# A change to a kernel

A Trainium2 kernel in Tile. Each change is traced through the code before it is run; then its result is given, and at the end why.

## The inputs

From the reference program:

~~~python
D_MODEL = 2048
BATCH = 1
SEQ = 256
DEPTH = 2
CHUNK = 64
N_LEFT_CHUNKS = 8
BAND = (N_LEFT_CHUNKS + 1) * CHUNK
HEAD_DIM = 64
N_HEADS = D_MODEL // HEAD_DIM
D_FF = 4 * D_MODEL
N_A_LAYERS = DEPTH // 2
N_B_LAYERS = DEPTH - N_A_LAYERS
DECAY_LORA = 96
ICLR_LORA = 96
GATE_LORA = 256
REL_CLIP = 256
RMS_EPS = 1e-6
GN_EPS = 64e-5
kernel_name = "rwkv7_yoco_chunk_band_attn_adaln"
_drawn_inputs = setup_inputs
def setup_inputs(seed: int = 0) -> dict:
    key = jax.random.key(seed)
    ks = iter(jax.random.split(key, 64))
    D = D_MODEL
    nrm = lambda shape, s: jax.random.normal(next(ks), shape, jnp.float32) * s
    nA, nB, L = N_A_LAYERS, N_B_LAYERS, DEPTH
    return {
        "x": nrm((BATCH, SEQ, D), 1.0),
        "c": nrm((BATCH, D), 1.0),
        "w_ada": nrm((L, D, 6 * D), 0.5 * D ** -0.5),
        "b_ada": nrm((L, 6 * D), 0.01),
        "g_mix": 1.0 + nrm((L, D), 0.02),
        "g_mlp": 1.0 + nrm((L, D), 0.02),
        "w_up": nrm((L, D, D_FF), D ** -0.5),
        "w_down": nrm((L, D_FF, D), D_FF ** -0.5),
        "rwkv_mu": jax.random.uniform(next(ks), (nA, 6, D), jnp.float32),
        "rwkv_w_r": nrm((nA, D, D), D ** -0.5),
        "rwkv_w_k": nrm((nA, D, D), D ** -0.5),
        "rwkv_w_v": nrm((nA, D, D), D ** -0.5),
        "rwkv_w_o": nrm((nA, D, D), D ** -0.5),
        "rwkv_w0": -1.0 + nrm((nA, D), 0.5),
        "rwkv_w1": nrm((nA, D, DECAY_LORA), D ** -0.5),
        "rwkv_w2": nrm((nA, DECAY_LORA, D), 0.5 * DECAY_LORA ** -0.5),
        "rwkv_a0": nrm((nA, D), 0.5),
        "rwkv_a1": nrm((nA, D, ICLR_LORA), D ** -0.5),
        "rwkv_a2": nrm((nA, ICLR_LORA, D), 0.5 * ICLR_LORA ** -0.5),
        "rwkv_g1": nrm((nA, D, GATE_LORA), D ** -0.5),
        "rwkv_g2": nrm((nA, GATE_LORA, D), GATE_LORA ** -0.5),
        "rwkv_k_k": 0.85 + nrm((nA, D), 0.05),
        "rwkv_k_a": 1.0 + nrm((nA, D), 0.05),
        "rwkv_r_k": nrm((nA, N_HEADS, HEAD_DIM), 0.1),
        "rwkv_ln_w": 1.0 + nrm((nA, D), 0.02),
        "rwkv_ln_b": nrm((nA, D), 0.01),
        "attn_w_q": nrm((nB, D, D), D ** -0.5),
        "attn_w_o": nrm((nB, D, D), D ** -0.5),
        "attn_rel_bias": nrm((nB, N_HEADS, 2 * REL_CLIP + 1), 0.5),
        "w_ada_kv": nrm((D, 2 * D), 0.5 * D ** -0.5),
        "b_ada_kv": nrm((2 * D,), 0.01),
        "g_kv": 1.0 + nrm((D,), 0.02),
        "w_k_shared": nrm((D, D), D ** -0.5),
        "w_v_shared": nrm((D, D), D ** -0.5),
        "g_final": 1.0 + nrm((D,), 0.02),
    }
def setup_inputs(seed=0):
    import zlib
    import numpy as np
    out = dict(_drawn_inputs(seed))
    spreads = {}
    factors = {'g_mix': 5.607,
     'g_mlp': 8.757,
     'rwkv_k_k': 152.824,
     'rwkv_ln_w': 180.298,
     'rwkv_ln_b': 200.0,
     'b_ada_kv': 8.0,
     'g_kv': 53.864,
     'g_final': 24.487,
     'attn_rel_bias': 17.066}
    for name, (base, spread) in spreads.items():
        noise = np.random.default_rng([zlib.crc32(name.encode()), seed]).standard_normal(out[name].shape)
        drawn = base * np.exp(spread * noise) if base else spread * noise
        out[name] = __import__('jax').numpy.asarray(drawn.astype(out[name].dtype))
    for name, factor in factors.items():
        out[name] = (out[name] * factor).astype(out[name].dtype)
    return out
~~~

## The kernel

This version passes the check below. Parts that the changes do not touch are left out, as marked.

~~~python
import math
from contextlib import ExitStack, nullcontext
import numpy as np
import concourse.bacc as _bacc
import concourse.bass as bass
import concourse.tile as tile
from concourse import mybir
from concourse.bass_utils import run_bass_kernel_spmd
F32 = mybir.dt.float32
F32R = mybir.dt.float32r
AF = mybir.ActivationFunctionType
ALU = mybir.AluOpType
AX = mybir.AxisListType
P = 128
D = 2048
T = 256
KT = D // P
DFF = 8192
NQ = 2
FT = DFF // NQ // P
NPAIR = D // P
C = 64
H = C // 2
RMS_EPS = 1e-6
GN_EPS = 64e-5
SCALED = 12
TE = T + 2
HK = 8
VECS = ["g_mix0", "g_mix1", "g_mlp0", "g_mlp1", "g_kv", "g_final",
        "mu0", "mu1", "mu2", "mu3", "mu4", "mu5",
        "w0", "a0", "k_k", "k_a", "r_k", "ln_w", "ln_b"]
VI = {n: i for i, n in enumerate(VECS)}
def _constants():
    i = np.arange(C)
    parts, at = [], {}
    def put(name, a):
        a = np.asarray(a, np.float32)
        if a.shape[0] == C:
            a = np.concatenate([a, a], 0)
        at[name] = (sum(p.shape[1] for p in parts), a.shape[1])
        parts.append(a)
    put("cols", np.tile(np.array([RMS_EPS, GN_EPS, -0.5, 1.0, 1 / 32], np.float32), (P, 1)))
    put("ones", np.ones((P, P)))
    put("ident", np.eye(P))
    strict = (i[:, None] < i[None, :])
    incl = (i[:, None] <= i[None, :])
    put("ui", np.concatenate([strict, incl], 1))
    for l in range(5):
        b = 1 << l
        m = ((i[:, None] // (2 * b) == i[None, :] // (2 * b))
             & (i[:, None] % (2 * b) >= b) & (i[None, :] % (2 * b) < b))
        put(f"lev{l}", np.tile(-m.T[:H, :H].astype(np.float32), (2, 1)))
    put("eye", np.eye(C))
    put("eye_h", np.tile(np.eye(H), (2, 1)))
    p = np.arange(P)
    bones = (p[:, None] // C == p[None, :] // C).astype(np.float32)
    put("bones", bones)
    put("cen", np.eye(C) - 1 / C)
    put("reset", np.tile((np.arange(T) % C != 0).astype(np.float32), (P, 1)))
    return np.concatenate(parts, 1), at
CST, CST_AT = _constants()
QS = [slice(H * i, H * i + H) for i in range(4)]
C_RMS, C_GN, C_MHALF, C_ONE, C_32ND = range(5)
class Pair:
    EARLY = 8
    def __init__(self, body, j, v, tw, ta, tg, e01):
        self.b, self.j, self.v, self.tw, self.ta, self.tg, self.e01 = body, j, v, tw, ta, tg, e01
        self.heads = (slice(0, C), slice(C, P))
    def s(self, name="s", bufs=10):
        return self.b.pw.tile([P, T], F32, tag=name, bufs=bufs, name=name)
    def big(self, name, bufs):
        return self.b.pw.tile([P, 4, P], F32, tag=name, bufs=bufs, name=name)
    @staticmethod
    def ch(t):
        return t.rearrange("p (c t) -> p c t", t=C)
    def each(self, o, lhsT, rhs):
        for c in range(4):
            for K in self.heads:
                self.b.nc.tensor.matmul(o(c)[K], lhsT(c)[K], rhs(c)[K], start=True, stop=True)
    def tiles(self, o, lhsT, rhs, pairs):
        for c in range(4):
            for R, K in pairs:
                self.b.nc.tensor.matmul(o[QS[K], c, :], lhsT[QS[R], c, :], rhs[QS[R], c, :], start=True, stop=True,
                                        tile_position=(H * R, H * K))
    def parts(self, func, src, scale=1.0, eng=None):
        nc, pw = self.b.nc, self.b.pw
        H, L = (pw.tile([P, T], F32R, tag=n, bufs=2, name=n) for n in ("sH", "sL"))
        nc.scalar.activation(H, src, func, scale=scale)
        if func != AF.Copy:
            t = self.s("pt", 2)
            nc.scalar.activation(t, src, func, scale=scale)
            src = t
        (eng or nc.gpsimd).tensor_tensor(out=L, in0=src, in1=H, op=ALU.subtract)
        return H, L
    def head_sums(self, ps, parts):
        for i, t in enumerate(parts):
            self.b.nc.tensor.matmul(ps, self.b.bones, t, start=(i == 0), stop=(i == 1))
    def early(self):
        b, nc, j, k, r, v, s, ch = self.b, self.b.nc, self.j, self.k, self.r, self.v, self.s, self.ch
        pw, vec, cst, e01 = b.pw, b.vec, b.cst, self.e01
        lw = pw.tile([96, 2, P], F32, tag="lw", bufs=2, name="lw")
        nc.sync.dma_start(out=lw, in_=b.d["lora2"][j, :96, 0:2])
        self.lg = pw.tile([P, 2, P], F32, tag="lg", bufs=2, name="lg")
        nc.sync.dma_start(out=self.lg, in_=b.d["lora2"][j, :, 2:4])
        z = b.psm()
        nc.tensor.matmul(z[:, 0:T], lw[:, 0, :], self.tw, start=True, stop=True)
        nc.tensor.matmul(z[:, T:2 * T], lw[:, 1, :], self.ta, start=True, stop=True)
        sw, a = s(), s()
        for o, at, b0 in ((sw, 0, "w0"), (a, T, "a0")):
# ... lines 110 to 118 left out
        yield
        pss = b.psm()[:, :T]
        self.head_sums(pss, sq)
        cum = s()
        nc.vector.tensor_tensor_scan(out=cum, data0=cst("reset"), data1=sw, initial=0.0, op0=ALU.mult, op1=ALU.add)
        e0, e1 = e01[:, :, 0:C], e01[:, :, 1:C + 1]
        nc.scalar.activation(e1, ch(cum), AF.Exp, scale=-1.0)
        e2 = s()
        nc.scalar.activation(e2, cum, AF.Exp)
        self.pc = pw.tile([P, 4, 1], F32, tag="pc", bufs=3, name="pc")
        nc.gpsimd.tensor_copy(self.pc, e01[:, :, C:C + 1])
        yield
        rs, ss, rr = s(), s(), s()
# ... lines 132 to 134 left out
        nc.scalar.activation(rr, rs, AF.Square)
        km = s()
        nc.gpsimd.tensor_scalar(out=km, in0=a, scalar1=-1.0, scalar2=vec("k_a", j), op0=ALU.add, op1=ALU.mult)
        self.bh, self.kh = s("bh", 2), s("kh", 2)
        nc.gpsimd.tensor_tensor(out=self.bh, in0=a, in1=e2, op=ALU.mult)
        yield
        nc.vector.scalar_tensor_tensor(out=rr, in0=rr, scalar=-0.5, in1=ss, op0=ALU.mult, op1=ALU.mult)
        nc.vector.scalar_tensor_tensor(out=rs, in0=rr, scalar=1.5, in1=rs, op0=ALU.add, op1=ALU.mult)
        kk = s()
        nc.vector.scalar_tensor_tensor(out=kk, in0=k, scalar=vec("k_k", j), in1=rs, op0=ALU.mult, op1=ALU.mult)
        nc.vector.scalar_tensor_tensor(out=km, in0=km, scalar=1.0, in1=k, op0=ALU.add, op1=ALU.mult)
        yield
        kr = self.kr = self.big("kr", 3)
        nc.vector.tensor_tensor(out=kr[:, :, 0:C], in0=ch(kk), in1=e0, op=ALU.mult)
        nc.vector.tensor_tensor(out=self.bh, in0=self.bh, in1=kk, op=ALU.mult)
        nc.vector.tensor_tensor(out=kr[:, :, C:P], in0=ch(r), in1=e1, op=ALU.mult)
        rkp = s()
        nc.vector.scalar_tensor_tensor(out=rkp, in0=r, scalar=vec("r_k", j), in1=km, op0=ALU.mult, op1=ALU.mult)
        nc.vector.tensor_tensor(out=self.kh, in0=km, in1=e2, op=ALU.mult)
        rkp = self.parts(AF.Copy, rkp)
        yield
        bk = self.bk = pw.tile([P, 2, 4, C], F32, tag="bk", bufs=3, name="bk")
        pt = b.psm().rearrange("p (a c k) -> p a c k", a=2, c=4)
        self.each(lambda c: pt[:, 0, c, :], lambda c: ch(v)[:, c, :], lambda c: cst("cen"))
        nc.scalar.copy(bk[:, 1], pt[:, 0])
        yield
        pbn = b.psm()[:, :T]
        self.head_sums(pbn, rkp)
        nc.vector.tensor_tensor(out=v, in0=pbn, in1=v, op=ALU.mult)
        yield
    def invert(self):
        b, nc, s, ch, kr, bk, bh, kh = self.b, self.b.nc, self.s, self.ch, self.kr, self.bk, self.bh, self.kh
        cst, pp = b.cst, b.pp
        def every(name):
            return cst(name).unsqueeze(1).to_broadcast([P, 4, H])
        def half(name, bufs):
            return b.pw.tile([P, 4, H], F32, tag=name, bufs=bufs, name=name)
        ui = cst("ui").unsqueeze(1).to_broadcast([P, 4, P])
        pg = pp.tile([P, 4, P], F32, tag="gr", bufs=1, name="gr")
        self.each(lambda c: pg[:, c, :], lambda c: ch(bh)[:, c, :], lambda c: kr[:, c, :])
        da, co, u = half("da", 2), half("co", 2), half("u", 2)
        for i, K in enumerate(QS):
            n = H * (i % 2)
            nc.scalar.copy(da[K], pg[K, :, n:n + H])
        nc.gpsimd.tensor_tensor(out=u, in0=da, in1=every("lev0"), op=ALU.mult)
        for K in QS[::2]:
            nc.scalar.mul(co[K], pg[K, :, H:C], -1.0)
        ba = self.ba = self.big("ba", 2)
        nc.vector.tensor_tensor(out=u, in0=u, in1=every("eye_h"), op=ALU.add)
        nc.vector.tensor_tensor(out=ba[:, :, C:P], in0=pg[:, :, C:P], in1=ui[:, :, C:P], op=ALU.mult)
        ts = []
        for src in (bh, kh):
            t = s()
            nc.gpsimd.tensor_tensor(out=ch(t), in0=ch(src), in1=self.pc.to_broadcast([P, 4, C]), op=ALU.mult)
            ts.append(t)
        yield
        uf = self.u = b.uf[self.j % 2]
        down, up = ((0, 1), (2, 3)), ((1, 1), (3, 3))
        for l in range(1, 6):
            tt_, xs = half("tt", 1), half("xs", 1)
            nc.vector.transpose(out=tt_.rearrange("p c t -> p (c t)"), in_=u.rearrange("p c t -> p (c t)"))
            pi = pp.tile([P, 16, H], F32, tag="iv", bufs=1, name="iv")[:, 0:4, :]
            if l < 5:
                al = half("al", 2)
                nc.gpsimd.tensor_tensor(out=al, in0=da, in1=every(f"lev{l}"), op=ALU.mult)
                self.tiles(pi, al, tt_, [(i, i) for i in range(4)])
                nc.scalar.copy(xs, pi)
            else:
                self.tiles(pi, co, tt_, down)
                for i, K in enumerate(QS):
                    if i % 2:
                        nc.scalar.copy(xs[K], pi[K])
                    nc.gpsimd.tensor_copy(uf[K, :, H * (i % 2):H * (i % 2) + H], tt_[K])
            yield
            pi = pp.tile([P, 16, H], F32, tag="iv", bufs=1, name="iv")[:, 0:4, :]
            if l < 5:
                self.tiles(pi, xs, u, [(i, i) for i in range(4)])
                nc.vector.tensor_tensor(out=u, in0=u, in1=pi, op=ALU.add)
            else:
                self.tiles(pi, u, xs, up)
                for K in QS[1::2]:
                    nc.vector.tensor_copy(uf[K, :, 0:H], pi[K])
            if l == 1:
                pt = b.psm().rearrange("p (a c k) -> p a c k", a=2, c=4)
                for i, t in enumerate(ts):
                    self.each(lambda c: pt[:, i, c, :], lambda c: ch(t)[:, c, :], lambda c: cst("eye"))
                nc.scalar.copy(ba[:, :, 0:C], pt[:, 0])
                nc.scalar.copy(bk[:, 0], pt[:, 1])
            if l == 2:
                pg = pp.tile([P, 4, P], F32, tag="gr", bufs=1, name="gr")
                self.each(lambda c: pg[:, c, :], lambda c: ch(kh)[:, c, :], lambda c: kr[:, c, :])
                mk = self.mk = self.big("mk", 2)
                nc.vector.tensor_tensor(out=mk, in0=pg, in1=ui, op=ALU.mult)
            yield
    def late(self):
        b, nc, j, s, ch, v = self.b, self.b.nc, self.j, self.s, self.ch, self.v
        kr, ba, mk, bk, u, pc, heads = self.kr, self.ba, self.mk, self.bk, self.u, self.pc, self.heads
        pw, pp = b.pw, b.pp
        pyt = pp.tile([P, 2, T], F32, tag="py", bufs=1, name="py")
        py = pyt[:, 0, :]
        ra = self.big("ra", 1)
        zs = None
        for c in range(4):
            pch = pp.tile([P, 2, C], F32, tag="chn", bufs=1, name="chn")
            g = pw.tile([P, C], F32, tag="g", bufs=2, name="g")
            for K in heads:
                nc.tensor.matmul(pch[K, 0, :], mk[K, c, 0:C], bk[K, 1, c, :], start=True, stop=(c == 0))
            if c:
                for K in heads:
                    nc.tensor.matmul(pch[K, 0, :], kr[K, c, 0:C], zs[K, :], start=False, stop=True)
            nc.scalar.copy(g, pch[:, 0, :])
            if c == 0:
                pr = b.psm().rearrange("p (c k) -> p c k", c=4)
                self.each(lambda c: pr[:, c, :], lambda c: u[:, c, :], lambda c: ba[:, c, :])
                nc.scalar.mul(ra, pr, -1.0)
            yield
            if c < 3:
                for K in heads:
                    nc.tensor.matmul(pch[K, 1, :], bk[K, 0, c, :], bk[K, 1, c, :], start=True, stop=False)
                for K in heads:
                    nc.tensor.matmul(pch[K, 1, :], ra[K, c, 0:C], g[K, :], start=False, stop=True)
                zn = pw.tile([P, C], F32, tag="zs", bufs=2, name="zs")
                if c == 0:
                    nc.vector.tensor_copy(zn, pch[:, 1, :])
                else:
                    nc.vector.scalar_tensor_tensor(out=zn, in0=zs, scalar=pc[:, c, :], in1=pch[:, 1, :],
                                                   op0=ALU.mult, op1=ALU.add)
            for K in heads:
                nc.tensor.matmul(ch(py)[K, c, :], bk[K, 1, c, :], mk[K, c, C:P], start=True, stop=False)
            if c:
                for K in heads:
                    nc.tensor.matmul(ch(py)[K, c, :], zs[K, :], kr[K, c, C:P], start=False, stop=False)
            for K in heads:
                nc.tensor.matmul(ch(py)[K, c, :], g[K, :], ra[K, c, C:P], start=False, stop=True)
            if c < 3:
                zs = zn
            else:
                sq = self.parts(AF.Square, py, eng=nc.vector)
            yield
        var, pg = pyt[:, 1, :], pyt[:, 1, :]
        self.head_sums(var, sq)
        rg = s("sl", 3)
        nc.scalar.activation(rg, var, AF.Ln, scale=1.0 / C, bias=b.col(C_GN))
        nc.scalar.activation(rg, rg, AF.Exp, scale=-0.5)
        nc.vector.scalar_tensor_tensor(out=rg, in0=py, scalar=b.vec("ln_w", j), in1=rg, op0=ALU.mult, op1=ALU.mult)
        yield
        for i in range(2):
            nc.tensor.matmul(pg, self.lg[:, i, :], self.tg[:, i, :], start=(i == 0), stop=(i == 1))
        nc.vector.scalar_tensor_tensor(out=rg, in0=v, scalar=b.vec("ln_b", j), in1=rg, op0=ALU.add, op1=ALU.add)
        nc.vector.tensor_tensor(out=v, in0=pg, in1=rg, op=ALU.mult)
        yield
class Body:
    RAW_BUFS = 6
    MLP_RING = 6
    ATT_RING = 2
    W_BUFS = 3
    SLOTS = 11
    DRAIN_STEPS = (14, 14, 16)
    ADA_SLOTS = (1, 2, 4, 6, 8, 9)
    def __init__(self, ctx, tc, d):
        self.tc, self.nc, self.d, self.ctx = tc, tc.nc, d, ctx
    def cst(self, name, rows=slice(None)):
        o, n = CST_AT[name]
        return self.csts[rows, o:o + n]
    def col(self, i, rows=slice(None)):
        o, _ = CST_AT["cols"]
        return self.csts[rows, o + i:o + i + 1]
    def vec(self, name, kt=None):
        i = VI[name]
        return self.vecs[:, i, :] if kt is None else self.vecs[:, i, kt:kt + 1]
    def raw(self, src, shape=None, ring=None):
        pool, tag, bufs = ring or (self.wp, "raw", self.RAW_BUFS)
        t = pool.tile([P, HK * P], F32, tag=tag, bufs=bufs, name=tag)
        if shape is not None:
            t = t.rearrange("p (a b) -> p a b", a=shape)
        self.nc.sync.dma_start(out=t, in_=src)
        return t
    def halves(self, raw, lo=0):
        nc = self.nc
        H = self.wp.tile([P, HK, P], F32R, tag="wH", bufs=self.W_BUFS, name="wH")
        L = self.wp.tile([P, HK, P], F32R, tag="wL", bufs=self.W_BUFS, name="wL")
        Hf, Lf = (t.rearrange("p a b -> p (a b)")[:, lo:] for t in (H, L))
        raw = raw[:, lo:]
        nc.scalar.copy(Hf, raw)
        self.nhalf += 1
        eng = nc.gpsimd if self.pool_every and self.nhalf % self.pool_every == 0 else nc.vector
        eng.tensor_tensor(out=Lf, in0=raw, in1=Hf, op=ALU.subtract)
        return H, L
    def weight_part(self, src, lo, hi):
        half, at = lo // HK * HK * P, lo % HK * P
        t = self.wp.tile([P, HK * P], F32, tag="raw", bufs=self.RAW_BUFS, name="raw")
        n = at if hi == KT else 0
        self.nc.sync.dma_start(out=t[:, n:], in_=src[:, half + n:half + HK * P])
        return [self.halves(t, n)] * (KT // HK)
    def weight(self, src):
        return [self.halves(self.raw(src[:, i * HK * P:(i + 1) * HK * P])) for i in range(KT // HK)]
    def proj(self, ps, w, a, kts=(0, KT), first=True, last=True):
        nc = self.nc
        for kt in range(*kts):
            H, L = w[kt // HK]
            i = kt % HK
            nc.tensor.matmul(ps, H[:, i, :], a(kt)[:, 0, :], start=(first and kt == 0), stop=False)
            nc.tensor.matmul(ps, H[:, i, :], a(kt)[:, 1, :], start=False, stop=False)
            ins = nc.tensor.matmul(ps, L[:, i, :], a(kt)[:, 0, :], start=False, stop=(last and kt == KT - 1))
        return ins.ins
    def proj2(self, ps, w, a, kts=(0, KT), first=True, last=True):
        nc = self.nc
        for kt in range(*kts):
            H, L = w[kt // HK]
            i = kt % HK
            nc.tensor.matmul(ps, H[:, i, :], a(kt), start=(first and kt == 0), stop=False)
            ins = nc.tensor.matmul(ps[:, 0, :], L[:, i, :], a(kt)[:, 0, :], start=False,
                                   stop=(last and kt == KT - 1))
        return ins.ins
    def new_hl(self):
        return self.hp.tile([P, KT, 2, TE], F32R, tag="aHL", bufs=2, name="aHL")
    def ada_src(self, layer, part):
        if layer == "kv":
            at, w = 2 * 96 + 16 * part, self.d["w_ada_kv"]
        else:
            at, w = 96 * layer + 16 * part, self.d["w_ada"][layer]
        return w[:, part * D:(part + 1) * D], self.bada[:, at:at + KT]
    def ada_work(self, layer, part):
# ... lines 358 to 361 left out
        for half in range(KT // HK):
            self.fin(HK)
            acc = self.wp.tile([P, n_], F32, tag="acc", bufs=1, name="acc")
# ... lines 365 to 376 left out
    def ada_sum(self, acc, dst, half, bias):
        nc = self.nc
        ps = self.psm()[:, :HK]
        for n in range(HK):
            for g in range(0, P, 32):
                nc.tensor.matmul(ps[g:g + 32, n:n + 1], acc[:, n * P + g:n * P + g + 32], self.col(C_ONE),
                                 start=True, stop=True, tile_position=(0, g))
            if n == HK - 1:
                o = slice(half * HK, (half + 1) * HK)
                nc.vector.tensor_tensor(out=dst[:, o], in0=ps, in1=bias[:, o], op=ALU.add)
            yield
    def fin(self, n):
        for _ in range(n):
            next(self.fins, None)
    def ada_all(self):
        for layer, part in [(0, 2), (0, 4), (0, 3), (0, 5), ("kv", 1), ("kv", 0),
                            (1, 1), (1, 0), (1, 2), (1, 4), (1, 3), (1, 5)]:
            yield from self.ada_work(layer, part)
            self.ada_done.add((layer, part))
    def mark(self):
        dve = self.nc.vector.engine
        self.after = next(i for i in reversed(self.nc.cur_bb.bb.instructions) if i.engine == dve)
    def ada(self, n=1):
        with self.tc.issue_after(self.after) if self.after is not None else nullcontext():
            for _ in range(n):
                next(self.adas, None)
    def last_pe(self):
        pe = self.nc.tensor.engine
        return next(i for i in reversed(self.nc.cur_bb.bb.instructions) if i.engine == pe)
    def ada_need(self, *keys):
        while not all(k in self.ada_done for k in keys):
            next(self.adas, None)
        self.fin(HK)
    def gain(self, g, key):
        t = self.gains[g] = self.gp.tile([P, KT], F32, name=f"gain_{g}")
        self.nc.vector.scalar_tensor_tensor(out=t, in0=self.mods[key], scalar=1.0, in1=self.vec(g),
                                            op0=ALU.add, op1=ALU.mult)
        return t
    def ss_reset(self):
        self.ss = self.np.tile([P, T], F32, tag="ss", bufs=1, name="ss")
    def ss_add(self, x, n, eng=None):
        nc = self.nc
        if n == 0:
            nc.scalar.activation(self.ss, x, AF.Square)
        else:
            sq = self.scr[:, n % 2, :]
            nc.scalar.activation(sq, x, AF.Square)
            (eng or nc.gpsimd).tensor_tensor(out=self.ss, in0=self.ss, in1=sq, op=ALU.add)
    def rstd(self, ps=None):
        nc = self.nc
        if ps is None:
            ps = self.psm()[:, :T]
            nc.tensor.matmul(ps, self.cst("ones"), self.ss, start=True, stop=True)
        v, u = (self.scr[:, i, :] for i in (2, 3))
        nc.vector.tensor_scalar(out=v, in0=ps, scalar1=1.0 / D, scalar2=RMS_EPS, op0=ALU.mult, op1=ALU.add)
        y = self.np.tile([P, T], F32, tag="rstd", bufs=1, name="rstd")
# ... lines 433 to 438 left out
    def scaled(self, hl, n, x, gain):
        nc = self.nc
        H, L = hl[:, n, 0, 0:T], hl[:, n, 1, 0:T]
        g = gain[:, n:n + 1]
        nc.scalar.activation(H, x, AF.Copy, scale=g)
        nc.vector.scalar_tensor_tensor(out=L, in0=x, scalar=g, in1=H, op0=ALU.mult, op1=ALU.subtract)
    def normed(self, hl, g, rstd, gain, sh):
        nc = self.nc
        ns = range(4 * g, 4 * g + 4)
        t = self.scr
        nc.vector.tensor_tensor(out=t, in0=self.x[:, 4 * g:4 * g + 4, :],
                                in1=rstd.unsqueeze(1).to_broadcast([P, 4, T]), op=ALU.mult)
        for i, n in enumerate(ns):
            for o in (hl[:, n, 0, 0:T], t[:, i, :]):
                nc.scalar.activation(o, t[:, i, :], AF.Identity, scale=gain[:, n:n + 1], bias=sh[:, n:n + 1])
        nc.vector.tensor_tensor(out=hl[:, 4 * g:4 * g + 4, 1, 0:T], in0=t, in1=hl[:, 4 * g:4 * g + 4, 0, 0:T],
                                op=ALU.subtract)
    def shift_col(self, hl, sh):
        nc = self.nc
        H, L = hl[:, :, 0, :], hl[:, :, 1, :]
        s = sh.unsqueeze(2).to_broadcast([P, KT, TE - T])
        nc.scalar.copy(H[:, :, T:TE], s)
        nc.vector.tensor_tensor(out=L[:, :, T:TE], in0=s, in1=H[:, :, T:TE], op=ALU.subtract)
    def split(self, hl, n, src, eng=None):
        nc = self.nc
        H, L = hl[:, n, 0, 0:T], hl[:, n, 1, 0:T]
        nc.scalar.copy(H, src)
        (eng or nc.vector).tensor_tensor(out=L, in0=src, in1=H, op=ALU.subtract)
    def run(self):
        nc, tc, d = self.nc, self.tc, self.d
        ctx = self.ctx
        gp = self.gp = ctx.enter_context(tc.tile_pool(name="gp", bufs=1))
        self.wp = ctx.enter_context(tc.tile_pool(name="wp", bufs=2))
        nc.scalar.preload_act_table_set("natural_log_exp_and_others")
        self.hp = ctx.enter_context(tc.tile_pool(name="hp", bufs=2))
        self.csts = gp.tile([P, CST.shape[1]], F32, name="csts")
        self.vecs = gp.tile([P, len(VECS), KT], F32, name="vecs")
        self.bada = gp.tile([P, 2 * 96 + 32], F32, name="bada")
        self.ct = gp.tile([P, KT], F32, name="ct")
        nc.scalar.dma_start(out=self.ct, in_=d["c"])
        self.mods, self.gains = {}, {}
        for layer in (0, 1, "kv"):
            for part in range(2 if layer == "kv" else 6):
                self.mods[(layer, part)] = gp.tile([P, KT], F32, name=f"mod_{layer}_{part}")
        self.nhalf, self.pool_every = 0, 0
        self.after = None
        self.lazy, self.fins, self.ada_ring = False, iter(()), None
        self.ada_done = set()
        self.adas = self.ada_all()
        sv, sp = ExitStack(), ExitStack()
        v = self.layer_a(sv, sp)
        with ExitStack() as st:
            self.np = st.enter_context(tc.tile_pool(name="npl", bufs=1, side="right", reuse_waits="tile"))
            xp = st.enter_context(tc.tile_pool(name="xp", bufs=1, side="right", reuse_waits="tile"))
            self.scr = self.np.tile([P, 4, T], F32, name="scr")
            self.x = xp.tile([P, KT, T], F32, name="x")
# ... lines 495 to 500 left out
            with ExitStack() as s2:
                pp = s2.enter_context(tc.tile_pool(name="ps_m0", bufs=2, space=bass.MemoryType.PSUM, reuse_waits="tile"))
                self.psm = lambda: pp.tile([P, 512], F32, tag="m", bufs=2, name="m")
                hkv = self.mlp(s2, pp, 0, hl, (0, 3), "g_kv", ("kv", 1), ("kv", 0))
            with ExitStack() as s2:
                pp = s2.enter_context(tc.tile_pool(name="ps_at", bufs=2, space=bass.MemoryType.PSUM, reuse_waits="tile"))
                self.psm = lambda: pp.tile([P, 512], F32, tag="m", bufs=1, name="m")
# ... lines 508 to 510 left out
            with ExitStack() as s2:
                pp = s2.enter_context(tc.tile_pool(name="ps_m1", bufs=2, space=bass.MemoryType.PSUM, reuse_waits="tile"))
                self.psm = lambda: pp.tile([P, 512], F32, tag="m", bufs=2, name="m")
                self.mlp(s2, pp, 1, hl, (1, 3), None, None, None)
                r = self.rstd()
                for lo in range(0, KT, 4):
                    x = self.x[:, lo:lo + 4, :]
                    nc.vector.tensor_tensor(out=x, in0=x, in1=r.unsqueeze(1).to_broadcast([P, 4, T]), op=ALU.mult)
                    (nc.scalar if lo % 8 else nc.sync).dma_start(out=d["out"][:, lo:lo + 4, :], in_=x)
    def layer_a(self, st, sp):
        nc, tc, d = self.nc, self.tc, self.d
        pa = st.enter_context(tc.tile_pool(name="pa", bufs=1))
        v = pa.tile([P, KT, T], F32, name="v")
        tw = pa.tile([96, T], F32, name="tw")
        ta = pa.tile([96, T], F32, name="ta")
        tg = pa.tile([P, 2, T], F32, name="tg")
        with ExitStack() as s1:
            pp = s1.enter_context(tc.tile_pool(name="ps_a", bufs=2, space=bass.MemoryType.PSUM))
            self.psm = lambda: pp.tile([P, 512], F32, tag="m", bufs=1, name="m")
            s2 = s1.enter_context(ExitStack())
            ph = s2.enter_context(tc.tile_pool(name="ph", bufs=1))
            s3 = s2.enter_context(ExitStack())
            pb = self.np = s3.enter_context(tc.tile_pool(name="pb", bufs=1))
            self.scr = pb.tile([P, 4, T], F32, name="scr")
            h = ph.tile([P, KT, T + 1], F32, name="h")
            first = CST_AT["ident"][0]
            for q in range(4):
                nc.sync.dma_start(out=h[:, 4 * q:4 * q + 4, 1:T + 1], in_=d["x"][:, 4 * q:4 * q + 4, :])
            nc.scalar.dma_start(out=self.csts[:, :first], in_=d["cst"][:, :first])
            nc.scalar.dma_start(out=self.bada, in_=d["b_ada"])
            nc.scalar.dma_start(out=self.vecs, in_=d["vecs"])
            crep = pb.tile([P, KT, 32], F32, name="crep")
            nc.vector.tensor_copy(crep, self.ct.unsqueeze(2).to_broadcast([P, KT, 32]))
            nc.vector.memset(h[:, :, 0:1], 0.0)
            gain = self.gp.tile([P, KT], F32, name="gain_g_mix0")
            def ada_load(m):
                raws = {}
                for part in (1, 0):
                    for a in range(KT // HK):
                        raw = raws[part, a] = pb.tile([P, HK, P], F32, tag="rawa", bufs=6, name="rawa")
                        nc.sync.dma_start(out=raw, in_=d["w_ada0"][m, part, a])
                return raws
            def ada_products(m):
                raws = ada_load(m) if m else raws0
                ps = self.psm().rearrange("p (i n) -> p i n", i=4)
                for part in (1, 0):
                    for kt in range(KT):
                        g = 32 * (kt % 4)
                        nc.tensor.matmul(ps[g:g + 32, part, :], crep[:, kt, :], raws[part, kt // HK][:, kt % HK, :],
                                         start=(part == 1 and kt < 4), stop=(part == 0 and kt >= KT - 4),
                                         tile_position=(0, g))
                t = pb.tile([P, 2, P], F32, tag="adat", bufs=1, name="adat")
                nc.scalar.copy(t, ps[:, 0:2, :])
                return ps[:, 2, :], t
            def ada_vectors(m, sums):
                ps, t = sums
                for part in range(2):
                    for g in range(0, P, 32):
                        nc.tensor.matmul(ps[g:g + 32, part:part + 1], t[:, part, g:g + 32], self.col(C_32ND),
                                         start=True, stop=True, tile_position=(0, g))
                o = slice(m, m + 1)
                for part in (1, 0):
                    bias = self.ada_src(0, part)[1]
# ... lines 574 to 578 left out
            pss = pp.tile([P, 2, T], F32, tag="t", bufs=1, name="t")[:, 0, :]
            for n in range(KT):
# ... lines 581 to 583 left out
                else:
                    nc.scalar.activation(sq, x, AF.Square)
                nc.tensor.matmul(pss, self.cst("ones"), sq, start=(n == 0), stop=(n == KT - 1))
            ada_vectors(0, ada_products(0))
            r = self.rstd(pss)
            def diff(n):
                xx = ph.tile([P, T], F32, tag="xx", bufs=2, name="xx")
                (nc.gpsimd if n > 1 else nc.vector).tensor_tensor(out=xx, in0=h[:, n, 0:T], in1=h[:, n, 1:T + 1],
                                                                  op=ALU.subtract)
                return xx
            def behind():
                return tc.issue_after(self.last_pe())
            def mixed(m, n, xx):
                t = ph.tile([P, T], F32, tag="mix", bufs=4, name="mix")
                nc.vector.scalar_tensor_tensor(out=t, in0=xx, scalar=self.vec(f"mu{m}", n),
                                               in1=h[:, n, 1:T + 1], op0=ALU.mult, op1=ALU.add)
                return t
            xv, xk = self.new_hl(), self.new_hl()
            pv = [pp.tile([P, 2, T], F32, tag=f"v{i}", bufs=1, name=f"v{i}") for i in range(4)]
            pl = [pp.tile([P, 2, T], F32, tag=f"l{i}", bufs=1, name=f"l{i}") for i in range(2)]
            def v_part_weight(n):
                return self.halves(self.raw(d["w_v"][n // 4, n % 4])) if n < KT else None
            def v_part(g, i, tag="t"):
                H, L = self.v_next
                ps = pp.tile([P, 2, T], F32, tag=tag, bufs=1, name="t")
                for k in range(2):
                    for kt in range(4):
                        j = 2 * kt + k
                        a, b = (xv[:, 4 * g + kt, i, 0:T] for i in range(2))
                        nc.tensor.matmul(ps[:, k, :], H[:, j, :], a, start=(j == 0), stop=False)
                        nc.tensor.matmul(ps[:, k, :], H[:, j, :], b, start=False, stop=False)
                        nc.tensor.matmul(ps[:, k, :], L[:, j, :], a, start=False, stop=(j == 7))
# ... lines 616 to 621 left out
            for n in range(KT):
                lw = pb.tile([P, 448], F32, tag="lw1", bufs=3, name="lw1")
# ... lines 624 to 637 left out
                H, L = self.halves(raw)
# ... lines 639 to 681 left out
        with ExitStack() as s1:
            pw = self.pw = s1.enter_context(tc.tile_pool(name="pw", bufs=1, reuse_waits="tile"))
            pp = self.pp = sp.enter_context(tc.tile_pool(name="ps_b", bufs=1, space=bass.MemoryType.PSUM,
                                                         reuse_waits="tile"))
            self.psm = lambda: pp.tile([P, 512], F32, tag="ms", bufs=2, name="ms")
            e01 = [pw.tile([P, 4, C + 1], F32, name=f"e01_{i}") for i in range(2)]
            self.bones = pw.tile([P, P], F32R, name="bones")
            self.uf = [pw.tile([P, 4, C], F32, name=f"uf_{i}") for i in range(2)]
# ... lines 690 to 694 left out
            def proj_steps(pr):
                for dst, hl in (("k", xk), ("r", xr)):
# ... lines 697 to 699 left out
                    ps = pp.tile([P, 2, T], F32, tag="pj", bufs=2, name="pj")
                    for kt in range(KT):
                        self.proj2(ps, w, lambda kt: hl[:, kt, :, 0:T], (kt, kt + 1))
                        if kt == KT - 1:
                            t = pw.tile([P, T], F32, tag=dst, bufs=2, name=dst)
# ... lines 705 to 708 left out
            def out_steps():
# ... lines 710 to 712 left out
                for n, lo, hi in todo + [(n, 0, HK) for n in range(4, 8)]:
                    if n % 2 == 0 and lo == 0:
                        tag = ("pj", "pj", "gr", "iv")[n // 2]
                        ps = pp.tile([P, 2 * T], F32, tag=tag, bufs=1 + (tag == "pj"), name="o")
# ... lines 717 to 755 left out
    def out_proj(self, pp, wname, hl, gate, g, sc, sh, begun=()):
# ... lines 757 to 761 left out
        for n0 in range(0, KT, 2):
            sums = []
            self.mark()
            for n in (n0, n0 + 1):
# ... lines 766 to 772 left out
                else:
                    ps = pp.tile([P, 2, T], F32, tag="pj", bufs=2, name="pj")
# ... lines 775 to 790 left out
    def mlp(self, st, pp, layer, hl, up_sh, g, sc, sh):
        nc, tc, d = self.nc, self.tc, self.d
        hp = st.enter_context(tc.tile_pool(name=f"hid{layer}", bufs=1, reuse_waits="tile"))
# ... lines 794 to 796 left out
        for q in range(NQ):
            hid = []
            for f in range(FT):
# ... lines 800 to 802 left out
                ps = pp.tile([P, 2, T], F32, tag="pj", bufs=3, name="pj")
                t = hp.tile([P, T], F32, tag="t", bufs=2, name="t")
# ... lines 805 to 817 left out
                if f < FT - KT:
                    h = hp.tile([P, 2, T], F32R, tag="hHL", bufs=FT - KT + 1, name="hHL")
# ... lines 820 to 839 left out
            for n in range(KT):
                self.mark()
                ps = pp.tile([P, 2, T], F32, tag="pj", bufs=3, name="pj")
# ... lines 843 to 865 left out
    def ada_tick(self, layer):
        self.nticks = getattr(self, "nticks", 0) + 1
        self.ada(2 if self.nticks % 2 == 0 else 1)
    def attention(self, st, pp, hkv):
        nc, tc, d = self.nc, self.tc, self.d
        pk = st.enter_context(tc.tile_pool(name="pat", bufs=1, reuse_waits="tile"))
        self.ada_ring = (pk, "rawt", self.ATT_RING)
        ks = pk.tile([P, KT, T], F32, name="ks")
        vt = pk.tile([P, KT, 2, P], F32, name="vt")
        full = self.new_hl()
        def project(wsrc, hl, dst, ada, between=()):
            between = iter(between)
            self.mark()
            w = self.weight(wsrc)
            ps = pp.tile([P, 2, T], F32, tag="pj", bufs=2, name="pj")
            for kt in range(0, KT, 4):
                ins = self.proj2(ps, w, lambda kt: hl[:, kt, :, 0:T], (kt, kt + 4))
                with tc.issue_after(ins):
                    next(between, lambda: None)()
            nc.scalar.copy(dst, ps[:, 0, :])
            nc.vector.tensor_tensor(out=dst, in0=ps[:, 1, :], in1=dst, op=ALU.add)
            self.ada(ada)
        self.ada_need((1, 1), (1, 0))
        gain = self.gain("g_mix1", (1, 1))
        for j in range(KT):
            if j < SCALED:
                self.mark()
                w = self.weight(d["w_k_shared"][j])
                ps = pp.tile([P, 2, T], F32, tag="pj", bufs=2, name="pj").rearrange("p i t -> p (i t)")
# ... lines 895 to 897 left out
                b = pk.tile([P, 1], F32, tag="b", bufs=2, name="b")
# ... lines 899 to 911 left out
        def token_major(j, t):
            pt = self.psm().rearrange("p (a b) -> p a b", b=P)
            for tt in range(2):
                nc.tensor.transpose(pt[:, tt, :], t[:, tt * P:(tt + 1) * P], self.cst("ident"))
            nc.scalar.copy(vt[:, j, :, :], pt[:, 0:2, :])
        none = lambda: None
        turn = none
        for j in range(KT):
            t = pk.tile([P, T], F32, tag="vf", bufs=2, name="vf")
# ... lines 921 to 926 left out
        def scores(j, q):
            out = []
            for hd in range(2):
                K = slice(C * hd, C * hd + C)
                bias = pk.tile([P, 384], F32, tag="bias", bufs=4, name="bias")
# ... lines 932 to 934 left out
                S = pp.tile([P, 512], F32, tag="S", bufs=2, name="S")
                nc.tensor.matmul(S[:, 0:P], q[K, 0:P], ks[K, j, 0:P], start=True, stop=True)
                nc.tensor.matmul(S[:, P:384], q[K, P:T], ks[K, j, :], start=True, stop=True)
                s = pk.tile([P, 384], F32, tag="s", bufs=4, name="s")
                nc.vector.scalar_tensor_tensor(out=s, in0=S[:, 0:384], scalar=C ** -0.5, in1=bias,
                                               op0=ALU.mult, op1=ALU.add)
                m = pk.tile([P, 4], F32, tag="mx", bufs=4, name="mx")
# ... lines 942 to 951 left out
        def weighted(j, probs):
            po = pp.tile([P, T], F32, tag="po", bufs=1, name="po")
            sTs = []
            for s in probs:
                pT = pp.tile([P, 512], F32, tag="pT", bufs=2, name="pT")
                for i in range(3):
                    nc.tensor.transpose(pT[:, i * P:(i + 1) * P], s[:, i * P:(i + 1) * P], self.cst("ident"))
                sT = pk.tile([P, 384], F32, tag="sT", bufs=2, name="sT")
# ... lines 960 to 962 left out
            for hd, sT in enumerate(sTs):
                K = slice(C * hd, C * hd + C)
# ... lines 965 to 969 left out
        for j in range(KT + 2):
            last = weighted(j - 2, probs.pop(j - 2)) if j >= 2 else iter(())
            def score():
                if 0 < j <= KT:
                    probs[j - 1] = scores(j - 1, qs.pop(j - 1))
            step = lambda: next(last, None)
            if j < KT:
                qs[j] = pk.tile([P, T], F32, tag="q", bufs=3, name="q")
# ... lines 978 to 982 left out
def _cols(a):
    return np.ascontiguousarray(np.asarray(a).reshape(-1, KT, P).transpose(2, 0, 1))
def _pack(w):
    w = np.asarray(w)
    kb, nb = w.shape[0] // D, w.shape[1] // P
    w = w.reshape(kb, KT, P, nb, P).transpose(0, 3, 2, 1, 4)
    return np.ascontiguousarray(w).reshape(kb * nb, P, D)
# ... lines 990 to 1031 left out
def build(arrays):
    nc = _bacc.Bacc("TRN2", target_bir_lowering=False, num_devices=1)
    d = {n: nc.dram_tensor(n, a.shape, F32, kind="ExternalInput").ap() for n, a in arrays.items()}
    d["out"] = nc.dram_tensor("out", (P, KT, T), F32, kind="ExternalOutput").ap()
    with tile.TileContext(nc) as tc, ExitStack() as ctx:
        Body(ctx, tc, d).run()
    if not nc.is_finalized():
        nc.finalize()
    return nc
def kernel(**inputs):
    arrays = _arrange(**inputs)
    nc = build(arrays)
    r = run_bass_kernel_spmd(nc, [arrays], core_ids=[0])
    out = np.asarray(r.results[0]["out"])
    return out.transpose(1, 0, 2).reshape(D, T).T[None].copy()
~~~

## The check

Each version is built for the chip and then run in the instruction-level simulator with its race detector on. The run must end, and the outputs must be finite and agree with the reference within bounds. A version can fail by a data race, a semaphore race, a deadlock, NaN or inf, wrong values, a read of memory that it has not written, or a refusal by the build. The simulator fills memory that was never written with NaN and refuses most reads of bytes that still belong to an earlier tile. Tile gives a tile its slot at its first write; tiles of one tag take their slots in the order in which the code first writes them, while other ready work may be reordered; a deadlock over slots is found when the kernel is built.

## Change 1, to the kernel above

~~~diff
--- before.py
+++ after.py
@@ -65,7 +65,8 @@
     EARLY = 8
     def __init__(self, body, j, v, tw, ta, tg, e01):
         self.b, self.j, self.v, self.tw, self.ta, self.tg, self.e01 = body, j, v, tw, ta, tg, e01
-        self.heads = (slice(0, C), slice(C, P))
+        A, B = slice(0, C), slice(C, P)
+        self.heads = ((0, A, B), (1, B, A))
     def s(self, name="s", bufs=10):
         return self.b.pw.tile([P, T], F32, tag=name, bufs=bufs, name=name)
     def big(self, name, bufs):
@@ -73,10 +74,8 @@
     @staticmethod
     def ch(t):
         return t.rearrange("p (c t) -> p c t", t=C)
-    def each(self, o, lhsT, rhs):
-        for c in range(4):
-            for K in self.heads:
-                self.b.nc.tensor.matmul(o(c)[K], lhsT(c)[K], rhs(c)[K], start=True, stop=True)
+    def block(self, i, c):
+        return self.bkh[self.heads[i][1], c, i:i + 2, :].rearrange("p a t -> p (a t)")
     def tiles(self, o, lhsT, rhs, pairs):
         for c in range(4):
             for R, K in pairs:
@@ -135,8 +134,11 @@
         nc.scalar.activation(rr, rs, AF.Square)
         km = s()
         nc.gpsimd.tensor_scalar(out=km, in0=a, scalar1=-1.0, scalar2=vec("k_a", j), op0=ALU.add, op1=ALU.mult)
-        self.bh, self.kh = s("bh", 2), s("kh", 2)
-        nc.gpsimd.tensor_tensor(out=self.bh, in0=a, in1=e2, op=ALU.mult)
+        bh = s()
+        nc.gpsimd.tensor_tensor(out=bh, in0=a, in1=e2, op=ALU.mult)
+        self.dg = pw.tile([P, 4, C], F32, tag="dg", bufs=1, name="dg")
+        nc.gpsimd.tensor_tensor(out=self.dg, in0=cst("eye").unsqueeze(1).to_broadcast([P, 4, C]),
+                                in1=self.pc.to_broadcast([P, 4, C]), op=ALU.mult)
         yield
         nc.vector.scalar_tensor_tensor(out=rr, in0=rr, scalar=-0.5, in1=ss, op0=ALU.mult, op1=ALU.mult)
         nc.vector.scalar_tensor_tensor(out=rs, in0=rr, scalar=1.5, in1=rs, op0=ALU.add, op1=ALU.mult)
@@ -146,47 +148,52 @@
         yield
         kr = self.kr = self.big("kr", 3)
         nc.vector.tensor_tensor(out=kr[:, :, 0:C], in0=ch(kk), in1=e0, op=ALU.mult)
-        nc.vector.tensor_tensor(out=self.bh, in0=self.bh, in1=kk, op=ALU.mult)
+        bkh = self.bkh = pw.tile([P, 4, 3, C], F32, tag="bkh", bufs=1, name="bkh")
+        nc.vector.tensor_tensor(out=bkh[:, :, 1, :], in0=ch(bh), in1=ch(kk), op=ALU.mult)
         nc.vector.tensor_tensor(out=kr[:, :, C:P], in0=ch(r), in1=e1, op=ALU.mult)
         rkp = s()
         nc.vector.scalar_tensor_tensor(out=rkp, in0=r, scalar=vec("r_k", j), in1=km, op0=ALU.mult, op1=ALU.mult)
-        nc.vector.tensor_tensor(out=self.kh, in0=km, in1=e2, op=ALU.mult)
+        nc.vector.tensor_tensor(out=bkh[:, :, 0, :], in0=ch(km), in1=ch(e2), op=ALU.mult)
+        nc.scalar.copy(bkh[C:P, :, 2, :], bkh[C:P, :, 0, :])
         rkp = self.parts(AF.Copy, rkp)
         yield
-        bk = self.bk = pw.tile([P, 2, 4, C], F32, tag="bk", bufs=3, name="bk")
-        pt = b.psm().rearrange("p (a c k) -> p a c k", a=2, c=4)
-        self.each(lambda c: pt[:, 0, c, :], lambda c: ch(v)[:, c, :], lambda c: cst("cen"))
-        nc.scalar.copy(bk[:, 1], pt[:, 0])
+        G = self.G = pw.tile([P, 2, 4, C], F32, tag="G", bufs=2, name="G")
+        pt = b.psm().rearrange("p (a c k) -> p a c k", a=2, c=4)[:, 0]
+        for c in range(4):
+            for i, K, S in self.heads:
+                nc.tensor.matmul(pt[K, c, :], ch(v)[K, c, :], cst("cen")[K], start=True, stop=True)
+        for i, K, S in self.heads:
+            nc.scalar.copy(G[K, i], pt[K])
         yield
         pbn = b.psm()[:, :T]
         self.head_sums(pbn, rkp)
         nc.vector.tensor_tensor(out=v, in0=pbn, in1=v, op=ALU.mult)
         yield
     def invert(self):
-        b, nc, s, ch, kr, bk, bh, kh = self.b, self.b.nc, self.s, self.ch, self.kr, self.bk, self.bh, self.kh
+        b, nc, s, ch, kr = self.b, self.b.nc, self.s, self.ch, self.kr
         cst, pp = b.cst, b.pp
         def every(name):
             return cst(name).unsqueeze(1).to_broadcast([P, 4, H])
         def half(name, bufs):
             return b.pw.tile([P, 4, H], F32, tag=name, bufs=bufs, name=name)
         ui = cst("ui").unsqueeze(1).to_broadcast([P, 4, P])
-        pg = pp.tile([P, 4, P], F32, tag="gr", bufs=1, name="gr")
-        self.each(lambda c: pg[:, c, :], lambda c: ch(bh)[:, c, :], lambda c: kr[:, c, :])
+        X = self.X = b.pw.tile([P, 2, 4, 3, C], F32, tag="X", bufs=2, name="X")
+        pg = [pp.tile([P, 4, P], F32, tag="gr", bufs=1, name="gr"), b.psm().rearrange("p (c k) -> p c k", c=4)]
+        for c in range(4):
+            for i, K, S in self.heads:
+                nc.tensor.matmul(pg[i][:, c, :], self.block(i, c), kr[K, c, :], start=True, stop=True)
         da, co, u = half("da", 2), half("co", 2), half("u", 2)
         for i, K in enumerate(QS):
             n = H * (i % 2)
-            nc.scalar.copy(da[K], pg[K, :, n:n + H])
+            nc.scalar.copy(da[K], pg[1 - i // 2][K, :, n:n + H])
         nc.gpsimd.tensor_tensor(out=u, in0=da, in1=every("lev0"), op=ALU.mult)
-        for K in QS[::2]:
-            nc.scalar.mul(co[K], pg[K, :, H:C], -1.0)
-        ba = self.ba = self.big("ba", 2)
+        for i in range(2):
+            K = QS[2 * i]
+            nc.scalar.mul(co[K], pg[1 - i][K, :, H:C], -1.0)
         nc.vector.tensor_tensor(out=u, in0=u, in1=every("eye_h"), op=ALU.add)
-        nc.vector.tensor_tensor(out=ba[:, :, C:P], in0=pg[:, :, C:P], in1=ui[:, :, C:P], op=ALU.mult)
-        ts = []
-        for src in (bh, kh):
-            t = s()
-            nc.gpsimd.tensor_tensor(out=ch(t), in0=ch(src), in1=self.pc.to_broadcast([P, 4, C]), op=ALU.mult)
-            ts.append(t)
+        for i in range(2):
+            nc.vector.tensor_tensor(out=X[:, i, :, 0:2, :].rearrange("p c a t -> p c (a t)"), in0=pg[i], in1=ui,
+                                    op=ALU.mult)
         yield
         uf = self.u = b.uf[self.j % 2]
         down, up = ((0, 1), (2, 3)), ((1, 1), (3, 3))
@@ -213,59 +220,56 @@
             else:
                 self.tiles(pi, u, xs, up)
                 for K in QS[1::2]:
-                    nc.vector.tensor_copy(uf[K, :, 0:H], pi[K])
+                    nc.scalar.copy(uf[K, :, 0:H], pi[K])
             if l == 1:
-                pt = b.psm().rearrange("p (a c k) -> p a c k", a=2, c=4)
-                for i, t in enumerate(ts):
-                    self.each(lambda c: pt[:, i, c, :], lambda c: ch(t)[:, c, :], lambda c: cst("eye"))
-                nc.scalar.copy(ba[:, :, 0:C], pt[:, 0])
-                nc.scalar.copy(bk[:, 0], pt[:, 1])
-            if l == 2:
-                pg = pp.tile([P, 4, P], F32, tag="gr", bufs=1, name="gr")
-                self.each(lambda c: pg[:, c, :], lambda c: ch(kh)[:, c, :], lambda c: kr[:, c, :])
-                mk = self.mk = self.big("mk", 2)
-                nc.vector.tensor_tensor(out=mk, in0=pg, in1=ui, op=ALU.mult)
+                pt = [t.rearrange("p c k -> p (c k)").rearrange("p (a c k) -> p a c k", a=2, c=4)[:, 0]
+                      for t in (pp.tile([P, 4, P], F32, tag="gr", bufs=1, name="gr"),
+                                b.psm().rearrange("p (c k) -> p c k", c=4))]
+                for c in range(4):
+                    for i, K, S in self.heads:
+                        nc.tensor.matmul(pt[i][:, c, :], self.block(i, c), self.dg[K, c, :], start=True, stop=True)
+                for i in range(2):
+                    nc.scalar.copy(X[:, i, :, 2, :], pt[i])
             yield
     def late(self):
         b, nc, j, s, ch, v = self.b, self.b.nc, self.j, self.s, self.ch, self.v
-        kr, ba, mk, bk, u, pc, heads = self.kr, self.ba, self.mk, self.bk, self.u, self.pc, self.heads
+        kr, X, G, u, pc, heads = self.kr, self.X, self.G, self.u, self.pc, self.heads
         pw, pp = b.pw, b.pp
         pyt = pp.tile([P, 2, T], F32, tag="py", bufs=1, name="py")
         py = pyt[:, 0, :]
-        ra = self.big("ra", 1)
         zs = None
         for c in range(4):
             pch = pp.tile([P, 2, C], F32, tag="chn", bufs=1, name="chn")
-            g = pw.tile([P, C], F32, tag="g", bufs=2, name="g")
-            for K in heads:
-                nc.tensor.matmul(pch[K, 0, :], mk[K, c, 0:C], bk[K, 1, c, :], start=True, stop=(c == 0))
+            for i, K, S in heads:
+                nc.tensor.matmul(pch[S, 0, :], X[K, i, c, 0, :], G[K, i, c, :], start=True, stop=(c == 0))
             if c:
-                for K in heads:
-                    nc.tensor.matmul(pch[K, 0, :], kr[K, c, 0:C], zs[K, :], start=False, stop=True)
-            nc.scalar.copy(g, pch[:, 0, :])
-            if c == 0:
+                for i, K, S in heads:
+                    nc.tensor.matmul(pch[S, 0, :], kr[K, c, 0:C], zs[K, :], start=False, stop=True)
+            for i, K, S in heads:
+                nc.scalar.copy(G[S, i, c, :], pch[S, 0, :])
+            if c:
+                for i, K, S in heads:
+                    nc.tensor.matmul(ch(py)[K, c, :], zs[K, :], kr[K, c, C:P], start=True, stop=False)
+            else:
                 pr = b.psm().rearrange("p (c k) -> p c k", c=4)
-                self.each(lambda c: pr[:, c, :], lambda c: u[:, c, :], lambda c: ba[:, c, :])
-                nc.scalar.mul(ra, pr, -1.0)
+                for n in range(4):
+                    for i, K, S in heads:
+                        nc.tensor.matmul(pr[S, n, :], u[S, n, :], X[S, i, n, 1:3, :].rearrange("p a t -> p (a t)"),
+                                         start=True, stop=True)
+                for i, K, S in heads:
+                    nc.scalar.mul(X[S, i, :, 1:3, :].rearrange("p c a t -> p c (a t)"), pr[S], -1.0)
             yield
             if c < 3:
-                for K in heads:
-                    nc.tensor.matmul(pch[K, 1, :], bk[K, 0, c, :], bk[K, 1, c, :], start=True, stop=False)
-                for K in heads:
-                    nc.tensor.matmul(pch[K, 1, :], ra[K, c, 0:C], g[K, :], start=False, stop=True)
+                for i, K, S in heads:
+                    nc.tensor.matmul(pch[K, 1, :], X[:, i, c, 2, :], G[:, i, c, :], start=True, stop=True)
                 zn = pw.tile([P, C], F32, tag="zs", bufs=2, name="zs")
                 if c == 0:
-                    nc.vector.tensor_copy(zn, pch[:, 1, :])
+                    nc.scalar.copy(zn, pch[:, 1, :])
                 else:
                     nc.vector.scalar_tensor_tensor(out=zn, in0=zs, scalar=pc[:, c, :], in1=pch[:, 1, :],
                                                    op0=ALU.mult, op1=ALU.add)
-            for K in heads:
-                nc.tensor.matmul(ch(py)[K, c, :], bk[K, 1, c, :], mk[K, c, C:P], start=True, stop=False)
-            if c:
-                for K in heads:
-                    nc.tensor.matmul(ch(py)[K, c, :], zs[K, :], kr[K, c, C:P], start=False, stop=False)
-            for K in heads:
-                nc.tensor.matmul(ch(py)[K, c, :], g[K, :], ra[K, c, C:P], start=False, stop=True)
+            for i, K, S in heads:
+                nc.tensor.matmul(ch(py)[K, c, :], G[:, i, c, :], X[:, i, c, 1, :], start=(c == 0), stop=True)
             if c < 3:
                 zs = zn
             else:
~~~

### Trace

1. Hunks in order.
 - `heads` becomes `((0, A, B), (1, B, A))`. `each` goes. `block(i, c)` reads `bkh`.
 - `early`: `bh` is an ordinary `s()`; `dg` [P,4,64], bufs 1, is new. `bkh` [P,4,3,64], bufs 1, replaces tags `bh`/`kh`. `G` [P,2,4,64], bufs 2, replaces `bk`, bufs 3.
 - `invert`: `X` [P,2,4,3,64], bufs 2, replaces `ba` and `mk`. Two PSUM tiles (`gr`, `ms`) hold the Gram products. Slot 2 of `X` is filled at `l == 1`; the `l == 2` block goes.
 - `late`: `g` goes into `G`, `ra` into `X`; 128-row products replace pairs of 64-row ones.

2. Does `block` read only written bytes? For i=0 it takes partitions 0–63, slots 0 and 1: `km*e2` (kh) and `bh*kk` (bh), both written on all partitions. For i=1 it takes 64–127, slots 1 and 2: bh and the copy by `nc.scalar.copy(bkh[C:P, :, 2, :], bkh[C:P, :, 0, :])`. Slot 2 of partitions 0–63 stays unwritten, and no line reads it.

3. What lies in `pg`? `pg[0]` has head 0's kh·kr in rows 0–63 and bh·kr in 64–127; `pg[1]` has head 1's bh·kr in rows 0–63 and kh·kr in 64–127. Hence rows K of `pg[i]` are the kh part, rows S the bh part. `da` takes `pg[1 - i // 2]`: i=0,1 (partitions 0–63) read `pg[1]`, i=2,3 read `pg[0]`. These are the bh rows, so `u` holds head 1 in the lower half and head 0 in the upper. `co` reads `pg[1]` at QS[0] and `pg[0]` at QS[2], the same layout. The masks are equal in both halves, so the swap is harmless, provided that later reads use S; step 6 checks that.

4. Is each Gram bank safe? The Trainium skill's PSUM page says different row tiles must not write one bank at a time. Here `pg[0]` (tag `gr`) is written only from rows 0–63 and `pg[1]` (tag `ms`) only from 64–127; two live tiles share no bank. The same division holds for `pt[0]`, `pt[1]` at `l == 1`.

5. Does `X` get every byte? Slots 0:2 come from `pg[i]` times `ui`, 4×128 columns on all partitions: strict part to slot 0, inclusive to slot 1. There is one PSUM input and one SBUF input, legal on VectorE. Slot 2 comes from `block^T · dg`; with `dg = eye * pc`, out[token, k] = bkh[k, token]·pc[k], formerly `ts` times eye. `eye` is stacked to 128 rows by `put`, and `dg[K]` matches the partitions of `block`. `dg` is gpsimd on SBUF only. All close.

6. `late`, c=0. `pch[S, 0]` = `X[K, i, 0, 0]`ᵀ`G[K, i, 0]`: kh part times centred v, which `early` wrote in rows K of `G[:, i]`. Output is in rows S; `G[S, i, 0]` copies it on the same partitions. `pr[S, n] = u[S, n]ᵀ X[S, i, n, 1:3]` reads head i's inverse (step 3) and bh part. Rows S of slots 1 and 2 are overwritten by −`pr`; rows K keep kh. The old `ba` had T first, then inclusive; the new order is inclusive slot 1, T slot 2. `pch[K, 1]` uses slot 2 and `py` uses slot 1, matching the order.

7. Contraction over 128 rows: rows K give khᵀv, rows S give raᵀg. So `pch[K, 1]` equals the old two-matmul sum, and `G[:, i, c] · X[:, i, c, 1]` equals the old first and third `py` products. For c=1 and c=3, `zs[K]` and `kr[K]` add to `pch[S, 0]` and `py[K]` for the right head. No state product exists at c=0, as before; c=3 makes no `zn`.

8. Are accumulation bits right? For c=0 `py` gets one matmul with `start=(c == 0)` True. For c=1..3 the `zs` product has `start=True`, the later one False. `first_mm` clears bank × quadrant bits, so an open group in the same quadrants would be lost: between the two `py` matmuls only `pch`, other banks, and other pairs' tiles are written; `py` has its own tag. `pch[S, 0]` starts in both halves, then accumulates at c>0, in disjoint quadrants. `pch[K, 1]` starts after slot 0 is complete. Clearing leaves data, so slot 0 stays readable.

9. Do row tiles meet in `pch` or `py`? In `pch` slot 0, rows A feed quadrants B and rows B feed quadrants A, so no quadrant has two row tiles. Slot 1 has full rows, but needs `G[S]`, copied from slot 0, hence a wait. In `py` a 64-row product is followed by a 128-row one into the same quadrants with no such wait on the former. The skill page speaks of different row tiles of one tiling mode; the full-row matmul covers the rows of the earlier one, and MATMULs start and complete in program order. Nothing shown makes this a collision, though it is a remaining risk.

10. Could single slots lock? `bkh` and `dg` of pair j+1 wait for pair j's `l == 1` matmuls. Those need `gr`, a `ms` slot and earlier parts of `invert`. The `ms` tiles of `early(j+1)` in between: `pss` is read before `dg`; the `cen` tile depends on `v` and `G`; `pbn` depends on `rkp`, made from `r` and `km`, not `bkh`. Values held for the `bkh` write are `bh`, `kk`, `km`, `e2`: four of ten `s` slots. No cycle.

11. `G` falls from 3 to 2 slots though `kr` stays at 3. If `early(j+2)` overlaps `late(j)`, the `G(j+2)` copy waits for `late(j)`'s c=3 reads while its `cen` tile holds one `ms` slot. The other `ms` slot serves `pr(j)`, `pbn` and `invert(j+1)` in turn, none of which needs `G(j+2)`. `chn`, `py`, `zs` belong to `late` alone, and `X` has two slots for `late(j)` and `invert(j+1)`. `sH`/`sL` of `rkp` are freed by `pbn`. So it stalls without a cycle. The interleaving of pairs, lines 717–755, is left out.

12. Space: removed per partition bh+kh 4, bk 6, ba 4, mk 4, ra 2, g 0.5 = 20.5 KiB; added dg 1, bkh 3, G 4, X 12 = 20 KiB. It shrinks. PSUM tags are unchanged.

13. Placement: `pch[S, 0]` has operands at 0 and output at 64, or the reverse. The skill's TensorE page takes row from operand start and column from output start, both at multiples of 32, so (0,64) and (64,0) are legal.

14. Weighing: no wrong index, unwritten read or cycle was found. The riskiest new access is `G[:, i, c, :]` with `X[:, i, c, 1, :]`, whose two halves come from different stages; `nc.scalar.copy(G[S, i, c, :], pch[S, 0, :])` and the `nc.scalar.mul` into `X[S, i, :, 1:3, :]` close it. Remaining doubts are the unseen pair schedule with `G` at two slots, and the mixed row heights in `py`. The forecast is a pass.

Verdict before the run: it passes the check (chance of passing: 82 in 100).

### Result

The version passed the check. It also gave the right result on a Trainium2 chip.

## Why change 1 passed

A near version failed with a data race:

~~~text
PsumBankConflict: PSUM bank conflict (core 0): PE WRITE(ms_2879) and the earlier PE WRITE(ms_2879) both use PSUM bank 2, partitions 0-31, and nothing orders them: the earlier instruction is PE instruction #1654 and engine PE is only synchronized with PE instructions through #1644. PSUM collision: two Tensor Engine matmuls from different row tiles (stationary operands at SBUF partitions 0 and 64, tiling mode 64x128) write the same PSUM bank quadrant (partitions 0-127 and 0-127) without ordering. The PE array runs different row tiles of one tiling mode concurrently; on trn2 this is NRT error 1004 (PSUM_COLLISION) at 4 or more fp32 columns per matmul and silently wrong sums at 1-2 columns.
[cut]
~~~

From that version to this one (the hunks that bear on the fault; 4 others are left out):

~~~diff
--- before.py
+++ after.py
@@ -223,9 +223,12 @@
                     nc.scalar.copy(uf[K, :, 0:H], pi[K])
             if l == 1:
-                pt = b.psm().rearrange("p (a c k) -> p a c k", a=2, c=4)
+                pt = [t.rearrange("p c k -> p (c k)").rearrange("p (a c k) -> p a c k", a=2, c=4)[:, 0]
+                      for t in (pp.tile([P, 4, P], F32, tag="gr", bufs=1, name="gr"),
+                                b.psm().rearrange("p (c k) -> p c k", c=4))]
                 for c in range(4):
                     for i, K, S in self.heads:
-                        nc.tensor.matmul(pt[:, i, c, :], self.block(i, c), self.dg[K, c, :], start=True, stop=True)
-                nc.scalar.copy(X[:, :, :, 2, :], pt)
+                        nc.tensor.matmul(pt[i][:, c, :], self.block(i, c), self.dg[K, c, :], start=True, stop=True)
+                for i in range(2):
+                    nc.scalar.copy(X[:, i, :, 2, :], pt[i])
             yield
     def late(self):
@@ -239,10 +242,10 @@
             pch = pp.tile([P, 2, C], F32, tag="chn", bufs=1, name="chn")
             for i, K, S in heads:
-                nc.tensor.matmul(pch[K, 0, :], X[S, i, c, 0, :], G[S, i, c, :], start=True, stop=(c == 0))
+                nc.tensor.matmul(pch[S, 0, :], X[K, i, c, 0, :], G[K, i, c, :], start=True, stop=(c == 0))
             if c:
                 for i, K, S in heads:
-                    nc.tensor.matmul(pch[K, 0, :], kr[K, c, 0:C], zs[K, :], start=False, stop=True)
+                    nc.tensor.matmul(pch[S, 0, :], kr[K, c, 0:C], zs[K, :], start=False, stop=True)
             for i, K, S in heads:
-                nc.scalar.copy(G[K, i, c, :], pch[K, 0, :])
+                nc.scalar.copy(G[S, i, c, :], pch[S, 0, :])
             if c:
                 for i, K, S in heads:
~~~

The place that could most easily have broken is the transposing product at `l == 1`. `self.block(i, c)` has its rows at partitions 0–63 for i=0 and 64–127 for i=1, and each product writes all 128 partitions. The line `nc.tensor.matmul(pt[i][:, c, :], self.block(i, c), ...)` gives each row tile its own PSUM tile: `gr` for i=0, `ms` for i=1.

The near version wrote `pt[:, i, c, :]` into one `b.psm()` tile. That fits the message: `ms_2879`, stationary operands at 0 and 64, mode 64x128, both writes over partitions 0-127. The deciding rule is in the message and the PSUM skill page: two row tiles of one tiling mode must not write one bank × quadrant unordered. Program order does not separate them. The former kernel's `each` wrote rows K to partitions K, hence disjoint quadrants.

A second hazard stood in the near `late`, likely and not run on its own: `pch[K, 0, :]` took `X[S, ...]` from rows S, then for c>0 `kr[K, ...]` from rows K, into the same quadrants. In the passing version both products for `pch[S, 0, :]` come from rows K, so each quadrant is fed by one row tile.

The trace in hindsight. Step 4 decided it, with "The same division holds for `pt[0]`, `pt[1]` at `l == 1`"; step 9 closed `pch`. The space figures of step 12 recount to 20.5 and 20 KiB. Step 14 singled out the `G`/`X` operands as riskiest, whereas the near run points at the bank division.

Step 10's "`pss` is read before `dg`" rests on left-out lines, and step 11 on the unseen pair schedule; the build and run settle that no slot deadlock occurs here. Step 9's doubt about `py`, a 64-row product followed by a 128-row one, raised no simulator error, and the chip gave the right result in its run.

To carry over. When 64-row matmuls are widened to write all 128 partitions, list for each PSUM bank × quadrant the SBUF start partition of every matmul that writes it. Products from different row tiles of one mode need separate PSUM banks (here separate PSUM tiles), disjoint quadrants, or a wait or an explicit drain between them.
